# A change to a kernel

A Trainium2 kernel in raw Bass. Each change is traced through the code before it is run; then its result is given, and at the end why.

## The inputs

From the reference program:

~~~python
D_MODEL = 1024
BATCH = 1
SEQ = 256
DEPTH = 2
EPS = 1e-6
SB_HEADS = 8
SB_HEAD_DIM = D_MODEL // 16
SB_WIDTH = SB_HEADS * SB_HEAD_DIM
SB_BLOCK = 128
GLA_HEADS = 4
GLA_DV = D_MODEL // 8
GLA_DK = GLA_DV // 2
GLA_KW = GLA_HEADS * GLA_DK
GLA_VW = GLA_HEADS * GLA_DV
GLA_GATE_RANK = 16
GLA_GATE_NORM = 16.0
GLA_CHUNK = 64
AB_SPLITS = [SB_WIDTH, 2 * SB_WIDTH, 3 * SB_WIDTH,
             3 * SB_WIDTH + GLA_KW, 3 * SB_WIDTH + 2 * GLA_KW,
             3 * SB_WIDTH + 2 * GLA_KW + GLA_VW,
             3 * SB_WIDTH + 2 * GLA_KW + 2 * GLA_VW]
AB_IN = 3 * SB_WIDTH + 2 * GLA_KW + 2 * GLA_VW + GLA_GATE_RANK
AB_MIX = SB_WIDTH + GLA_VW
SGU_WIDTH = 2 * D_MODEL
SGU_GROUPS = 8
SGU_GROUP_DIM = SGU_WIDTH // SGU_GROUPS
SGU_CHUNK = 128
PEER_HEADS = 8
PEER_TOPK = 16
N_KEYS = 128
N_EXPERTS = N_KEYS * N_KEYS
PEER_QDIM = 256
PEER_QHALF = PEER_QDIM // 2
PEER_TOKEN_BLOCK = 128
kernel_name = "hybrid_sb_gla_sgu_peer"
_drawn_inputs = setup_inputs
def setup_inputs(seed: int = 0) -> dict:
    key = jax.random.key(seed)
    ks = jax.random.split(key, 20)
    n_even = (DEPTH + 1) // 2
    n_odd = DEPTH // 2
    nrm = jax.random.normal
    f32 = jnp.float32
    return {
        "x": nrm(ks[0], (BATCH, SEQ, D_MODEL), f32),
        "norm_mix": 1.0 + 0.02 * nrm(ks[1], (DEPTH, D_MODEL), f32),
        "norm_ffn": 1.0 + 0.02 * nrm(ks[2], (DEPTH, D_MODEL), f32),
        "ab_w_in": nrm(ks[3], (n_even, D_MODEL, AB_IN), f32) * D_MODEL ** -0.5,
        "ab_w_alpha2": nrm(ks[4], (n_even, GLA_GATE_RANK, GLA_KW), f32) * GLA_GATE_RANK ** -0.5,
        "ab_b_alpha2": 0.1 * nrm(ks[5], (n_even, GLA_KW), f32),
        "ab_gla_norm": 1.0 + 0.02 * nrm(ks[6], (n_even, GLA_VW), f32),
        "ab_w_out": nrm(ks[7], (n_even, AB_MIX, D_MODEL), f32) * AB_MIX ** -0.5,
        "c_w_in": nrm(ks[8], (n_odd, D_MODEL, 2 * SGU_WIDTH), f32) * D_MODEL ** -0.5,
        "c_v_norm": 1.0 + 0.02 * nrm(ks[9], (n_odd, SGU_WIDTH), f32),
        "c_w_spatial": nrm(ks[10], (n_odd, SGU_GROUPS, SGU_CHUNK, SGU_CHUNK), f32) * SGU_CHUNK ** -0.5,
        "c_b_spatial": 1.0 + 0.02 * nrm(ks[11], (n_odd, SGU_GROUPS, SGU_CHUNK), f32),
        "c_w_out": nrm(ks[12], (n_odd, SGU_WIDTH, D_MODEL), f32) * SGU_WIDTH ** -0.5,
        "peer_w_q": nrm(ks[13], (DEPTH, D_MODEL, PEER_HEADS * PEER_QDIM), f32) * D_MODEL ** -0.5,
        "peer_subkeys": nrm(ks[14], (DEPTH, PEER_HEADS, 2, N_KEYS, PEER_QHALF), f32) * PEER_QHALF ** -0.5,
        "peer_u": nrm(ks[15], (DEPTH, N_EXPERTS, D_MODEL), f32) * D_MODEL ** -0.5,
        "peer_v": nrm(ks[16], (DEPTH, N_EXPERTS, D_MODEL), f32) * PEER_HEADS ** -0.5,
        "final_norm": 1.0 + 0.02 * nrm(ks[17], (D_MODEL,), f32),
    }
def setup_inputs(seed=0):
    import zlib
    import numpy as np
    out = dict(_drawn_inputs(seed))
    spreads = {}
    factors = {}
    for name, (base, spread) in spreads.items():
        noise = np.random.default_rng([zlib.crc32(name.encode()), seed]).standard_normal(out[name].shape)
        drawn = base * np.exp(spread * noise) if base else spread * noise
        out[name] = __import__('jax').numpy.asarray(drawn.astype(out[name].dtype))
    for name, factor in factors.items():
        out[name] = (out[name] * factor).astype(out[name].dtype)
    return out
~~~

## The kernel

This version passes the check below. Parts that the changes do not touch are left out, as marked.

~~~python
import concourse.bass as bass
from concourse import mybir
from collections import namedtuple
from contextlib import ExitStack
P = 128
NBLK = 2
T = P * NBLK
D = 1024
KT = D // P
CH = 512
EPS = 1e-6
SBH, SBD = 8, 64
GH, GDK, GDV, GC = 4, 64, 128, 64
RANK = 16
GATE_NORM = 16.0
SGW, SGG, SGC = 2048, 8, 256
PH, TOPK, NK = 8, 16, 128
# ... lines 18 to 24 stand in the diff
PQ = 2 * PHEADS
WB = 4
BATCHES = 6
N_CONSTS = 2
# ... lines 29 to 35 stand in the diff
    return {"TRANSPOSE": lambda: 2 * len(args[0]), "PROJQK": lambda: 4, "PROJV": lambda: NBLK,
# ... lines 37 to 42 stand in the diff
TAKES = {"HTAKE": "TRANSPOSE", "QTAKE": "QPROD", "DTAKE": "QDOT", "QMORE": "QPROD", "ZMORE": "ZPROJ", "OMORE": "MIXO",
         "ZTAKE": "ZPROJ", "GTAKE": "MIXG", "TTAKE": "MIXT", "OTAKE": "MIXO"}
# ... lines 45 to 47 left out
def chunks_of(kind, args):
    if kind == "QPROD":
        layer, b, m, heads = args
        return int(layer == 1 or (b == 0 and not first_chunk_holds(layer, m)))
    if kind in ("GG", "GV"):
        return int(kind == "GG" and args[0] == 0)
    return {"PROJQK": 2, "PROJV": 1, "GQ": 1, "WOUT": 2, "ZPROJ": 1, "MIXO": 2}.get(kind, 0)
def in_batch(i):
    if i < 2:
# ... lines 57 to 62 stand in the diff
O_PIECES = 8
TK_PARTS = 6
def gather_with(layer, b, *schedules):
    behind = {}
    for step, stage in (entry for schedule in schedules for entry in schedule):
        behind.setdefault(step, []).append(stage)
    out, at = [("ACC", layer, b)], 0
    for step in range(STEPS):
        if step in behind or step + 1 == STEPS:
# ... lines 72 to 80 left out
def projected(at, layer, b, m, gap=2):
# ... lines 82 to 87 left out
    return out[:4] + [("GEXP", layer, b, hd)] + out[4:]
def ranked(at, layer, b, hd, gap=1):
# ... lines 90 to 96 stand in the diff
    out = [(0, ("QKEYS", 1))] if b == 0 else []
    out += [(1, ("ADD", 0, b))] + normed(1, "mix1", b) + [(4, ("TRANSPOSE", (b,), "mix1")), (6, ("HTAKE", (b,), "mix1"))]
    at = 7
    for j in (4, 5, 6, 7, 0, 1, 2, 3):
        out += [(at, ("ZPROJ", b, j))] + [(at + 2 * q, ("ZMORE", b, j, q)) for q in range(1, Z_PIECES)]
# ... lines 102 to 108 stand in the diff
        out += [(at, ("MIXO", b, n))] + [(at + 2 * q, ("OMORE", b, n, q)) for q in range(1, O_PIECES)]
        at += 2 * O_PIECES
        out += [(at, ("OTAKE", b, n))]
    out += normed(at, "ffn1", b) + [(at + 3, ("TRANSPOSE", (b,), "ffn1")), (at + 4, ("HTAKE", (b,), "ffn1"))]
# ... lines 113 to 128 left out
PLAN = ([("COLS",)] + normed_now("mix0", 0, 1) + transposed("mix0", 0, 1)
        + [("PROJQK",), ("STICKZ", 0), ("STICKZ", 1), ("SOFT", 0), ("LOG", 0), ("SOFT", 1), ("LOG", 1), ("PROJV",),
# ... lines 131 to 137 stand in the diff
        + scored(0, 0, 0, (1,)) + ranked_now(0, 0, 0)
        + [("LOG", 2, 3, 4, 5), ("DTAKE", 0, 0, 0, (1,)), ("STICKE", 2), ("STICKE", 3), ("STICKE", 4), ("STICKE", 5),
           ("GLAOUT", 1)]
        + gather_with(0, 0, parts_of_layer0())
        + gather_with(0, 1, trunk_for(0), rest_of_layer0())
# ... lines 143 to 149 stand in the diff
    bank = chunk = x_writes = 0
    banks, chunks = {}, {}
    for kind, *args in PLAN:
# ... lines 153 to 160 left out
        x_writes += kind in ("ADD", "OADD") or (kind == "OTAKE" and args[1] == 1)
BANKS = {}
QUERIES = {}
for _kind, _args, _at in walk():
# ... lines 165 to 171 stand in the diff
    ACT = mybir.ActivationFunctionType
    AX = mybir.AxisListType
    ctx = ExitStack()
    with ctx:
        def sb(name, shape, dt=f32):
            return ctx.enter_context(nc.sbuf_tensor(name, shape, dt))
        def sem(name):
            return ctx.enter_context(nc.semaphore(name))
# ... lines 180 to 182 left out
        mixT = sb("mixT", [P, KT, T])
        weights = sb("weights", [P, 2, KT, CH])
        ring = sb("ring", [P, SLOTS, 2 * D])
        z = sb("z", [P, 2 * SGW])
        scores = sb("scores", [P, 2 * PH * NK])
# ... lines 188 to 196 stand in the diff
        diag = sb("diag", [P, SLOTS, P])
        ident = sb("ident", [P, P])
        digits = sb("digits", [P, TOPK])
        w_alpha = sb("w_alpha", [RANK, GH * GDK])
        w_rank = sb("w_rank", [P, KT, RANK])
        squares = sb("squares", [P, 16])
        roots = sb("roots", [P, 2, 16])
        scale = sb("scale", [P, 16])
# ... lines 205 to 221 left out
        def slots(k, n=1):
            return ring[:, :, :].rearrange("p a b -> p (a b)")[:, k * D:(k + n) * D]
        first_chunk = z[:, :].rearrange("p (k n) -> p k n", n=CH)
        suffix = stick_masks[:, 0:2, :]
        before = stick_masks[:, 2, :]
        beyond = stick_masks[:, 3, :]
        gain_cols = consts[:, MIX_COLS:MIX_COLS + 2 * KT]
# ... lines 229 to 234 stand in the diff
        prob0 = slots(3).rearrange("p (j t) -> p j t", t=P)
        kin = slots(4)[:, 0:2 * T].rearrange("p (j t) -> p j t", t=T)
        kdz = slots(5)[:, 0:768].rearrange("p (c j t) -> p c j t", c=3, j=2)
        kd = slots(6)[:, 0:768].rearrange("p (c j t) -> p c j t", c=3, j=2)
        v_g = [slots(k)[:, 0:CH] for k in (7, 13)]
# ... lines 240 to 253 stand in the diff
        chunk_in = [sem(f"chunk_in{k}") for k in range(2)]
        half_used = sem("half_used")
        first_chunk_in = sem("first_chunk_in")
        out_full = sem("out_full")
# ... lines 258 to 267 stand in the diff
        sq_ready = sem("sq_ready")
        mean_ready = sem("mean_ready")
        root_ready = sem("root_ready")
        h_ready = sem("h_ready")
# ... lines 272 to 282 left out
        sums_full = sem("sums_full")
# ... lines 284 to 287 left out
        v_ready = sem("v_ready")
        row_in = [sem(f"row_in{k}") for k in range(SLOTS)]
# ... lines 290 to 295 left out
        def await_bank(eng, n):
            eng.wait_ge(full[n % WB], n // WB + 1)
            return work[n % WB]
        def claim_bank(eng, n):
            if n >= WB:
                eng.wait_ge(free[n % WB], n // WB)
            return work[n % WB]
# ... lines 303 to 305 left out
        def first_step(layer, b):
            return (2 * layer + b) * STEPS
# ... lines 308 to 311 left out
        def halves(bank, n=2):
            return bank[:, :].rearrange("p (j t) -> p j t", j=n)
        uv_rows = peer_uv.rearrange("l e d -> (l e) d")
        block = ctx.enter_context(nc.Block())
# ... lines 316 to 322 stand in the diff
            def load_chunk(n, src, used):
                if n >= 2:
# ... lines 325 to 334 stand in the diff
                if kind == "COLS":
                    for b in range(NBLK):
# ... lines 337 to 348 stand in the diff
                    sp.dma_start(w_rank[:, :, :], ab_w_rank).then_inc(consts_in, 16)
                elif kind == "PROJV":
                    load_chunk(chunk, ab_w_in[2], filled(bank + 1))
                elif kind == "GQ":
                    load_chunk(chunk, ab_w_in[3], filled(BANKS["GK",]))
                    for k in range(2):
                        sp.dma_start(gv_chunk[k], ab_w_in[4][:, k * KT // 2:(k + 1) * KT // 2, :]).then_inc(gv_chunk_in, 16)
# ... lines 356 to 360 left out
                elif kind == "GLAREAD" and args[0] == 0:
                    sp.wait_ge(*filled(bank))
                    sp.wait_ge(gla_states, 2)
                    sp.wait_ge(prob_ready, 2)
                    sp.dma_start(first_chunk, peer_w_q[0, 0]).then_inc(first_chunk_in, 16)
                elif kind == "SPATIAL":
                    sp.wait_ge(*filled(BANKS["SOUT", 1]))
                    sp.dma_start(spatialT[:, :, :], c_spatial).then_inc(spatial_in, 16)
                elif kind == "QKEYS":
# ... lines 370 to 386 stand in the diff
                    halves_used += 1
                    for kh in range(2):
                        load_chunk(chunk + kh, c_w_out[kh, args[1]],
                                   filled(bank) if kh else (half_used, halves_used))
                elif kind == "FINISH":
                    for n in range(2):
                        sp.wait_ge(h_ready, norms + n + 1)
                        sp.dma_start(out[0, (NBLK - 1) * P:, n * CH:(n + 1) * CH], h[:, NBLK - 1, n * CH:(n + 1) * CH])\
                            .then_inc(stored, 16)
                elif kind == "STORE":
                    sp.wait_ge(h_ready, norms)
                    sp.dma_start(out[0, args[0] * P:(args[0] + 1) * P, :], h[:, args[0], :]).then_inc(stored, 16)
            sp.wait_ge(stored, 16 * (NBLK + 1))
        @block.gpsimd
        def _(pool):
# ... lines 402 to 428 left out
            for kind, args, at in walk():
                bank, chunk = at.bank, at.chunk
                if kind == "CAUSAL":
                    pool.wait_ge(spatial_in, 16)
                    pool.affine_select(out=spatialT[:, :, :], in_=spatialT[:, :, :], compare_op=ALU.is_ge, fill=0.0, base=0,
                                       pattern=[[0, SGG], [1, P]], channel_multiplier=-1).then_inc(spatial_masked, 1)
                elif kind == "GS":
                    for b in range(NBLK):
                        n = bank + b
                        pool.wait_ge(free[n % WB], n // WB + 1)
# ... lines 439 to 442 left out
                elif kind == "GATHER":
                    layer, b, i0, i1 = args
                    for step in range(i0, i1):
                        t = first_step(layer, b) + step
# ... lines 447 to 461 stand in the diff
            seen = {"dve": 0, "norm": 0, "root": 0}
            def link(ins):
                links[0] += 1
                ins.then_inc(act_link, 1)
                act.wait_ge(act_link, links[0])
# ... lines 467 to 483 left out
            def take_hT(n, b):
                for half in range(2):
                    w = await_bank(act, n + half)
                    nc.scalar.activation(hT[:, half * 4:half * 4 + 4, b * P:(b + 1) * P], halves(w, 4), ACT.Copy)\
                        .then_inc(free[(n + half) % WB], 1)
            act.dma_start(w_alpha[:, :], ab_w_alpha2).then_inc(consts_in, 16)
            def stick_soft(batches):
# ... lines 491 to 497 left out
                for i in batches:
                    nc.scalar.activation(stick[i], stick[i], ACT.Ln, bias=1.0).then_inc(soft_ready, 1)
# ... lines 500 to 507 left out
            for kind, args, at in walk():
                bank, chunk = at.bank, at.chunk
                if kind == "PROJQK":
                    for j in range(2):
                        w = await_bank(act, bank + j)
                        nc.scalar.activation(qT[:, 2 * j:2 * j + 2, :], halves(w), ACT.Copy, scale=SBD ** -0.5)\
                            .then_inc(free[(bank + j) % WB], 1)
                    act.wait_ge(masks, N_MASKS)
                    w = halves(await_bank(act, bank + 3))
# ... lines 517 to 520 left out
                    last.then_inc(free[(bank + 3) % WB], 1)
# ... lines 522 to 525 left out
                elif kind == "PROJV":
                    for b in range(NBLK):
                        w = await_bank(act, bank + b)
                        nc.scalar.activation(v_sb[:, b, :], w[:, :], ACT.Copy).then_inc(free[(bank + b) % WB], 1)
                elif kind == "RANK":
                    w = await_bank(act, bank)
                    nc.scalar.activation(alphaT[:, :], w[0:RANK, 0:T], ACT.Copy).then_inc(free[bank % WB], 1)
                elif kind == "ALPHA":
                    w = await_bank(act, bank)
                    act.wait_ge(cols_in, 16)
# ... lines 536 to 539 left out
                    act.sem_inc(free[bank % WB], 1)
# ... lines 541 to 543 left out
                elif kind == "GQ":
# ... lines 545 to 547 left out
                    nc.scalar.activation(edec, t1, ACT.Exp, scale=1.0 / GATE_NORM).then_inc(act_out, 1)
                elif kind == "GV":
                    w = await_bank(act, bank)
                    nc.scalar.activation(v_g[args[0]], w[:, :], ACT.Copy).then_inc(free[bank % WB], 1)
                elif kind == "GG":
                    w = await_bank(act, bank)
                    nc.scalar.activation(gg[args[0]], w[:, :], ACT.Sigmoid).then_inc(act_out, 1)
                elif kind == "KD":
                    for k in range(2):
                        w = await_bank(act, bank + k)
                        n = 4 if k == 0 else 2
                        dst = kd[:, 2 * k:2 * k + n // 2].rearrange("p c j t -> p (c j t)")
                        nc.scalar.activation(dst, w[:, 0:n * P], ACT.Copy).then_inc(free[(bank + k) % WB], 1)
                elif kind == "GS":
                    for b in range(NBLK):
                        w = await_bank(act, bank + b)
                        nc.scalar.activation(scT[:, b], halves(w, GH), ACT.Copy).then_inc(free[(bank + b) % WB], 1)
                elif kind == "SOUT":
                    b = args[0]
                    w = await_bank(act, bank)
                    nc.scalar.activation(mixT[:, 0:4, b * P:(b + 1) * P], halves(w, 4), ACT.Copy).then_inc(free[bank % WB], 1)
                elif kind == "GLAOUT":
                    b = args[0]
                    w = await_bank(act, at.banks["GLAREAD", b])
# ... lines 572 to 577 left out
                elif kind == "NORM":
                    for b in args[1]:
# ... lines 580 to 585 stand in the diff
                elif kind == "QTAKE":
                    width = len(args[3]) * 2 * P
                    w = await_bank(act, bank)
                    nc.scalar.activation(queries[:, QUERIES[*args,], 0:width], w[:, 0:width], ACT.Copy).then_inc(free[bank % WB], 1)
                elif kind == "DTAKE":
                    layer, b, m, heads = args
                    width, at0 = len(heads) * 2 * NK, (m * PHEADS + heads[0]) * 2 * NK
                    w = await_bank(act, bank)
                    nc.scalar.activation(score_rows(layer, b)[:, at0:at0 + width], w[:, 0:width], ACT.Copy).then_inc(free[bank % WB], 1)
                elif kind == "GEXP":
                    act.wait_ge(gate_shifted, 1 + IDS_ORDER[tuple(args)])
                    g = head_of(gates, args[1], args[2])
                    nc.scalar.activation(g, g, ACT.Exp).then_inc(gate_exp, 1)
# ... lines 599 to 605 stand in the diff
                                                  scale=gates[:, b, step:step + 1]))
                        nc.scalar.activation(diag[:, k, :], ident[:, :], ACT.Copy, scale=gelus[:, k:k + 1])\
                            .then_inc(diag_ready, 1)
                elif kind == "FINISH":
                    b = NBLK - 1
                    act.wait_ge(rows_used, first_step(2, 0))
# ... lines 612 to 618 left out
                elif kind == "ZTAKE":
                    w = await_bank(act, bank)
                    cols = slice(args[1] * CH, (args[1] + 1) * CH)
                    nc.scalar.activation(z[:, cols], w[:, :], ACT.Gelu).then_inc(free[bank % WB], 1)
                elif kind == "VNORM":
                    for j in range(4, 8):
                        n = at.banks["ZPROJ", args[0], j]
                        act.wait_ge(free[n % WB], n // WB + 1)
# ... lines 627 to 633 left out
                elif kind == "TTAKE":
                    w = await_bank(act, bank)
                    nc.scalar.activation(mixT1[:, 4 * args[1]:4 * args[1] + 4, :], halves(w, 4), ACT.Copy)\
                        .then_inc(free[bank % WB], 1)
        @block.vector
        def _(dve):
# ... lines 640 to 642 left out
            def link(ins):
                links[0] += 1
                ins.then_inc(dve_link, 1)
                dve.wait_ge(dve_link, links[0])
# ... lines 647 to 649 left out
            def norm_mean():
# ... lines 651 to 653 left out
                nc.vector.tensor_scalar(roots[:, 0, k:k + 1], squares[:, k:k + 1], 1.0 / D, EPS, ALU.mult, ALU.add)\
                    .then_inc(mean_ready, 1)
            def norm_scale(b, name):
                k = seen["scale"]
# ... lines 658 to 670 stand in the diff
                for j in range(2):
                    for r in range(2):
                        rows = slice(64 * r, 64 * r + 64)
                        last = nc.vector.tensor_copy(kz[rows, 2 * j + r, :], w[rows, j, :])
                last.then_inc(free[n0 % WB], 1)
# ... lines 676 to 687 left out
            def gla_take(n, dst):
                w = await_bank(dve, n)
                link(nc.vector.tensor_copy(dst, w[:, :]))
                dve.sem_inc(free[n % WB], 1)
            def gla_silu(n, b):
                await_act()
                link(nc.vector.tensor_tensor(gg[b], gg[b], work[n % WB][:, :], ALU.mult))
                dve.sem_inc(free[n % WB], 1)
            def gla_gated():
# ... lines 697 to 702 left out
                for c in range(3):
                    cols = slice(c * GC, (c + 1) * GC)
# ... lines 705 to 709 left out
            def gla_carry(n0, chunks):
                for n, c in enumerate(chunks, n0):
                    w = await_bank(dve, n)
# ... lines 713 to 725 left out
                    dve.sem_inc(free[n % WB], 1)
            def gla_norm(n, b):
# ... lines 728 to 733 left out
                for hd in range(GH):
                    cols = slice(hd * GDV, (hd + 1) * GDV)
# ... lines 736 to 799 left out
            for kind, args, at in walk():
# ... lines 801 to 824 left out
                elif kind == "HTAKE" and args[1].startswith("mix"):
                    dve.wait_ge(cols_in, 16)
                    g0 = int(args[1] == "mix1") * KT
                    for n in range(bank, bank + 2 * len(args[0])):
                        half, b = (n - bank) % 2, args[0][(n - bank) // 2]
                        g = g0 + half * 4
                        w = await_bank(dve, n)
                        nc.vector.tensor_tensor(hT[:, half * 4:half * 4 + 4, b * P:(b + 1) * P], halves(w, 4),
                                                gain_cols[:, g:g + 4].unsqueeze(2).to_broadcast([P, 4, P]), ALU.mult)\
                            .then_inc(free[n % WB], 1)
                elif kind == "GLAOUT":
                    b = args[0]
                    gla_norm(at.banks["GLAREAD", b], b)
                    w = await_bank(dve, bank)
                    nc.vector.tensor_tensor(mixT[:, 4:8, b * P:(b + 1) * P], halves(w, GH),
                                            gla_cols.unsqueeze(2).to_broadcast([P, GH, P]), ALU.mult)\
                        .then_inc(free[bank % WB], 1)
# ... lines 842 to 856 left out
                elif kind == "TOPK":
# ... lines 858 to 861 left out
                    if part == 0:
                        n = scores_bank[layer, b, hd]
                        dve.wait_ge(free[n % WB], n // WB + 1)
# ... lines 865 to 879 left out
                        gate_norm(layer, b, hd)
# ... lines 881 to 888 stand in the diff
                            op0=ALU.mult, op1=ALU.add, accum_out=dots[:, k:k + 1]).then_inc(dots_done, 1)
                elif kind == "ADD":
                    layer, b = args
                    dve.wait_ge(rows_used, first_step(layer, b) + STEPS)
                    nc.vector.tensor_copy(x[:, b, 0:CH], acc[2 * b][:, :])
                    nc.vector.tensor_copy(x[:, b, CH:D], acc[2 * b + 1][:, :]).then_inc(x_ready, 1)
                elif kind == "FINISH":
                    b, k = NBLK - 1, LAST_COL
                    await_act()
                    link(nc.vector.tensor_tensor(squares[:, k:k + 1], squares[:, k:k + 1], squares[:, k + 1:k + 2], ALU.add))
                    nc.vector.tensor_scalar(roots[:, 0, k:k + 1], squares[:, k:k + 1], 1.0 / D, EPS, ALU.mult, ALU.add)\
# ... lines 900 to 910 stand in the diff
                    nc.vector.tensor_scalar(roots[:, 0, k:k + 1], squares[:, k:k + 1], 1.0 / SGW, EPS, ALU.mult, ALU.add)\
                        .then_inc(dve_out, 1)
                elif kind == "VSCALE":
                    b, half = args
                    k = VNORM_COL + b
# ... lines 916 to 926 stand in the diff
                    dve.wait_ge(free[n % WB], n // WB + 1)
                    w = await_bank(dve, bank)
# ... lines 929 to 932 left out
                    last.then_inc(free[bank % WB], 1)
                elif kind == "OTAKE":
                    b, n = args
                    w = await_bank(dve, bank)
                    xs = x[:, b, n * CH:(n + 1) * CH]
                    link(nc.vector.tensor_tensor(xs, xs, w[:, :], ALU.add))
                    dve.sem_inc(free[bank % WB], 1)
                    if n == 1:
                        dve.sem_inc(x_ready, 1)
        @block.tensor
        def _(pe):
# ... lines 944 to 946 left out
            def make_hT(n, b):
                seen["norm"] += 1
                pe.wait_ge(h_ready, seen["norm"])
                for half in range(2):
                    w = claim_bank(pe, n + half)
                    for c in range(4):
                        k = half * 4 + c
                        last = transpose(w[:, c * P:(c + 1) * P], h[:, b, k * P:(k + 1) * P])
                    last.then_inc(full[(n + half) % WB], 1)
            def fill_transposed(n, src):
                w = claim_bank(pe, n)
# ... lines 958 to 963 stand in the diff
            def wide(n, wt, cols, tiles=range(CH // P)):
                width = cols.stop - cols.start
                per = CH // width
                for i, t in enumerate(tiles):
# ... lines 968 to 973 left out
                    if i % per == per - 1 or i == len(tiles) - 1:
                        last.then_inc(full[(n + i // per) % WB], 1)
            def tall(n, chunk, src, b, q=0, pieces=1):
# ... lines 977 to 981 left out
                if q == pieces - 1:
                    last.then_inc(full[n % WB], 1)
            def query_tile(n, chunk, layer, b, m, heads, i=0):
# ... lines 985 to 994 left out
                if i == 2 * len(heads) - 1:
                    last.then_inc(full[n % WB], 1)
            def sgu_out(n, chunk, b, q=0):
# ... lines 998 to 1005 left out
                if q == O_PIECES - 1:
                    last.then_inc(full[n % WB], 1)
                elif q == O_PIECES // 2 - 1:
                    last.then_inc(half_used, 1)
            def gate_input(n):
# ... lines 1011 to 1014 left out
                last.then_inc(full[n % WB], 1)
            def gate_logits(n):
# ... lines 1017 to 1020 left out
                last.then_inc(full[n % WB], 1)
# ... lines 1022 to 1051 left out
            def gla_out(n, b):
# ... lines 1053 to 1055 left out
                for hd in range(GH):
                    cols = slice(hd * GDV, (hd + 1) * GDV)
# ... lines 1058 to 1085 left out
            def stick_out(n, b):
                pe.wait_ge(prob_ready, BATCHES if b else 2)
                w = claim_bank(pe, n)
                for j in range(4):
                    for r in range(2):
                        hd = 2 * j + r
                        rows, cols = slice(64 * r, 64 * r + 64), slice(hd * SBD, (hd + 1) * SBD)
# ... lines 1093 to 1098 left out
            for kind, args, at in walk():
# ... lines 1100 to 1117 left out
                elif kind == "GQ":
                    wide(bank, await_chunk(pe, chunk), slice(0, T), range(0, 2))
                elif kind == "GK":
                    wide(bank, await_chunk(pe, at.chunk - 1), slice(0, T), range(2, 4))
# ... lines 1122 to 1165 left out
                elif kind == "QDOT":
# ... lines 1167 to 1173 left out
                    last.then_inc(full[bank % WB], 1)
                elif kind == "ACC":
                    layer, b = args
                    pe.wait_ge(x_ready, at.x_writes)
                    for n in range(2):
                        nc.tensor.matmul(acc[2 * b + n][:, :], ident[:, :], x[:, b, n * CH:(n + 1) * CH],
                                         start=True, stop=True)
                elif kind == "GATHER":
# ... lines 1182 to 1188 stand in the diff
                                                    start=False, stop=True, skip_group_check=True)
                        last.then_inc(rows_used, 1)
                elif kind == "ZPROJ":
# ... lines 1192 to 1197 stand in the diff
                    pe.wait_ge(v_ready, 2 * b + 1 + k // 2)
                    w = claim_bank(pe, bank)
                    for g in (2 * k, 2 * k + 1):
                        last = nc.tensor.matmul(w[:, g % 2 * SGC:(g % 2 + 1) * SGC], spatialT[:, g, :],
                                                z[:, SGW + g * SGC:SGW + (g + 1) * SGC], start=True, stop=True)
                    last.then_inc(full[bank % WB], 1)
# ... lines 1204 to 1213 left out
def kernel(**inputs):
# ... lines 1215 to 1218 left out
    def chunks(w):
        k, n = w.shape
        return w.reshape(k // D, KT, P, n // CH, CH).transpose(0, 3, 2, 1, 4)
    i = inputs
    w_in = i["ab_w_in"][0]
# ... lines 1224 to 1237 stand in the diff
        "peer_keys": i["peer_subkeys"].transpose(0, 4, 1, 2, 3).reshape(2, P, 2 * PH, NK),
        "peer_uv": _np.concatenate([i["peer_u"], i["peer_v"]], axis=2),
    }
    nc = _bacc.Bacc("TRN2", target_bir_lowering=False, num_devices=1)
    arrays, args = {}, []
# ... lines 1243 to 1250 left out
~~~

## The check

Each version is built for the chip and then run in the instruction-level simulator with its race detector on. The run must end, and the outputs must be finite and agree with the reference within bounds. A version can fail by a data race, a semaphore race, a deadlock, NaN or inf, wrong values, a read of memory that it has not written, or a refusal by the build. The simulator fills memory that was never written with NaN and refuses most reads of bytes that still belong to an earlier tile.

## Change 1, to the kernel above

~~~diff
--- before.py
+++ after.py
@@ -18,7 +18,7 @@
 NE = PH * TOPK
 NEG = -1.0e30
 LOWEST = -3.0e38
-SLOTS = 8
+SLOTS = 10
 STEPS = NE
 PARTS = 4
 PHEADS = PH // PARTS
@@ -29,7 +29,9 @@
 N_MASKS = 14
 IDENT_MASKS = 2
 MIX_COLS, GLA_COLS, ALPHA_COLS, BIAS_COLS = 0, 2 * KT, 2 * KT + GH, 2 * KT + GH + 2
-N_COLS = BIAS_COLS + SGG
+GAIN_COLS = BIAS_COLS + SGG
+VNORM_COLS = GAIN_COLS + 3 * KT
+N_COLS = VNORM_COLS + SGW // P
 LAST_COL = 11
 VNORM_COL = 14
 def banks_of(kind, args):
@@ -37,6 +39,7 @@
             "RANK": lambda: 1, "ALPHA": lambda: 1, "GQ": lambda: 1, "GK": lambda: 1, "GG": lambda: 1, "GV": lambda: 1,
             "KD": lambda: 2, "GS": lambda: NBLK, "KV": lambda: 2 if args[0] == 0 else 1, "SOUT": lambda: 1,
             "GLAREAD": lambda: 1, "GLAOUT": lambda: 1,
+            "VEC": lambda: 2, "VVEC": lambda: 2,
             "QPROD": lambda: 1, "QDOT": lambda: 1,
             "ZPROJ": lambda: 1, "MIXG": lambda: 1, "MIXT": lambda: 1, "MIXO": lambda: 1,
             }.get(kind, lambda: 0)()
@@ -57,6 +60,7 @@
         return [(hd, 0, 0) for hd in range(4 * i, 4 * i + 4)]
     return [(hd, kb, 1) for hd in (2 * i - 4, 2 * i - 3) for kb in range(NBLK)]
 STICK_BANK = (0, 1, 2, 3, 0, 1)
+GAINS = ("ffn0", "ffn1", "final")
 ALL = tuple(range(PHEADS))
 TILES = 2 * PHEADS
 Z_PIECES = 4
@@ -90,7 +94,8 @@
     out = [(at + gap * part, ("TOPK", layer, b, hd, part)) for part in range(TK_PARTS)]
     return out[:4] + [(at + gap * 3, ("GEXP", layer, b, hd))] + out[4:]
 def normed(at, name, b):
-    return [(at, ("NORM", name, (b,))), (at + 1, ("NMEAN", name, b)), (at + 2, ("NSCALE", name, b))]
+    vec = [(at + 1, ("VEC", name, b))] if name in GAINS else []
+    return [(at, ("NORM", name, (b,)))] + vec + [(at + 1, ("NMEAN", name, b)), (at + 2, ("NSCALE", name, b))]
 def normed_now(name, *blocks):
     return [("NORM", name, blocks)] + [(part, name, b) for b in blocks for part in ("NMEAN", "NSCALE")]
 def trunk_for(b):
@@ -102,7 +107,8 @@
         at += 2 * Z_PIECES
         out += [(at - 1, ("ZTAKE", b, j))]
         if j == 7:
-            out += [(at, ("VNORM", b)), (at + 2, ("VMEAN", b)), (at + 3, ("VSCALE", b, 0)), (at + 4, ("VSCALE", b, 1))]
+            out += [(at, ("VNORM", b)), (at + 2, ("VMEAN", b)), (at + 2, ("VVEC", b, 0)), (at + 3, ("VSCALE", b, 0)),
+                    (at + 3, ("VVEC", b, 1)), (at + 4, ("VSCALE", b, 1))]
         elif j < 4:
             out += [(at - 2, ("MIXG", b, j)), (at, ("GTAKE", b, j)), (at + 1, ("MIXT", b, j)), (at + 3, ("TTAKE", b, j))]
     for n in range(2):
@@ -131,7 +137,7 @@
            ("RANK",), ("QKEYS", 0), ("STICKE", 0), ("ALPHA",), ("STICKE", 1), ("GQ",), ("GK",), ("GG", 0), ("KD",),
            ("GG", 1), ("GS",), ("GV", 0), ("WOUT",), ("SOUT", 0), ("KV", 0),
            ("OUT", 0, 0, 0), ("GLAREAD", 0), ("OUT", 0, 1, 0), ("GLAOUT", 0), ("STICKZ", 2), ("STICKZ", 3),
-           ("OUT", 0, 0, 1), ("OUT", 0, 1, 1), ("OADD", 0), *normed_now("ffn0", 0), ("GV", 1),
+           ("OUT", 0, 0, 1), ("OUT", 0, 1, 1), ("OADD", 0), ("VEC", "ffn0", 0), *normed_now("ffn0", 0), ("GV", 1),
            ("TRANSPOSE", (0,), "ffn0"), ("HTAKE", (0,), "ffn0")]
         + scored(0, 0, 0, (0,))[:-1] + [("KV", 1), ("QDOT", 0, 0, 0, (0,)), ("DTAKE", 0, 0, 0, (0,)),
            ("STICKZ", 4), ("STICKZ", 5), ("GLAREAD", 1), ("SOFT", 2, 3, 4, 5)]
@@ -143,7 +149,6 @@
         + gather_with(1, 0, parts_for(0), trunk_for(1))
         + gather_with(1, 1, [(1, ("ADD", 1, 0))], parts_for(1), normed(14, "final", 0) + [(16, ("STORE", 0))])
         + [("FINISH",)])
-GAIN_SLOT = {"ffn0": (0, 1), "ffn1": (1, 1), "final": (0, 2)}
 IDS_ORDER = {stage[1:]: k for k, stage in enumerate(s for s in PLAN if s[0] == "GEXP")}
 Place = namedtuple("Place", "bank chunk x_writes banks")
 def walk():
@@ -165,7 +170,7 @@
     BANKS[_kind, *_args] = _at.bank
     if _kind == "QPROD":
         QUERIES[*_args,] = len(QUERIES) % 3
-def trunk(nc, x_in, cols, gains, ab_w_in, ab_w_rank, ab_w_alpha2, ab_w_out, c_w_in, c_v_norm, c_spatial, c_w_out,
+def trunk(nc, x_in, cols, ab_w_in, ab_w_rank, ab_w_alpha2, ab_w_out, c_w_in, c_spatial, c_w_out,
           peer_w_q, peer_keys, peer_uv, out):
     f32, i32, u32 = mybir.dt.float32, mybir.dt.int32, mybir.dt.uint32
     ALU = mybir.AluOpType
@@ -188,9 +193,7 @@
         scores1 = sb("scores1", [P, 2 * PH * NK])
         stick_masks = sb("stick_masks", [P, 4, P])
         last_decay = sb("last_decay", [P, 2])
-        gain = sb("gain", [P, 2, D])
         consts = sb("consts", [P, N_COLS])
-        v_norm = sb("v_norm", [P, SGW])
         keysT = sb("keysT", [P, 2 * PH, NK])
         spatialT = sb("spatialT", [P, SGG, P])
         queries = sb("queries", [P, 3, CH])
@@ -229,6 +232,7 @@
         gla_cols = consts[:, GLA_COLS:GLA_COLS + GH]
         b_alpha = consts[:, ALPHA_COLS:ALPHA_COLS + 2]
         b_spatial = consts[:, BIAS_COLS:BIAS_COLS + SGG]
+        gain_final = scores1[:, 0:D]
         resets = slots(5)[:, 768:768 + T]
         kz = slots(0, 2).rearrange("p (j t) -> p j t", t=T)
         qT = slots(2).rearrange("p (j t) -> p j t", t=T)
@@ -240,14 +244,14 @@
         gg = [slots(k)[:, CH:2 * CH] for k in (7, 13)]
         prob1 = scores1[:, :].rearrange("p (j k t) -> p j k t", k=NBLK, t=P)
         v_sb = spatialT[:, :, :].rearrange("p a b -> p (a b)").rearrange("p (b n) -> p b n", b=NBLK)
-        gv_chunk = [tile[:, :].rearrange("p (k n) -> p k n", n=CH) for tile in (scores1, v_norm)]
+        gv_chunk = [tile.rearrange("p (k n) -> p k n", n=CH) for tile in (scores1[:, :], slots(16, 2))]
         qz = slots(11).rearrange("p (j t) -> p j t", t=T)
         state = slots(12)[:, 0:768].rearrange("p (c j t) -> p c j t", c=3, j=2)
         og = slots(14).rearrange("p (b n) -> p b n", b=NBLK)
         scT = slots(15).rearrange("p (b j t) -> p b j t", b=NBLK, j=GH)
         za, t1, la, bc = (scores[:, k * CH:(k + 1) * CH] for k in range(4))
         eb, enb, edec = (z[:, k * CH:(k + 1) * CH] for k in range(3))
-        stick = [z[:, 1536 + i * CH:1536 + (i + 1) * CH] for i in range(2)] + [v_norm[:, i * CH:(i + 1) * CH] for i in range(4)]
+        stick = [z[:, 1536 + i * CH:1536 + (i + 1) * CH] for i in range(2)] + [slots(18, 2)[:, i * CH:(i + 1) * CH] for i in range(4)]
         mixT1 = mixT[:, :, :].rearrange("p a b -> p (a b)").rearrange("p (k t) -> p k t", t=P)
         full = [sem(f"bank_full{k}") for k in range(WB)]
         free = [sem(f"bank_free{k}") for k in range(WB)]
@@ -258,10 +262,9 @@
         x_in_sem = [sem(f"x_in{b}") for b in range(NBLK)]
         consts_in = sem("consts_in")
         cols_in = sem("cols_in")
-        gain_in = [sem(f"gain_in{k}") for k in range(2)]
+        gain_kept = sem("gain_kept")
         spatial_in = sem("spatial_in")
         keys_in = sem("keys_in")
-        v_norm_in = sem("v_norm_in")
         masks = sem("masks")
         spatial_masked = sem("spatial_masked")
         x_ready = sem("x_ready")
@@ -316,7 +319,6 @@
         @block.sync
         def _(sp):
             norms = 0
-            norms_with = {}
             chunk_free = []
             def filled(n):
                 return full[n % WB], n // WB + 1
@@ -325,10 +327,6 @@
                     sp.wait_ge(*chunk_free[n - 2])
                 sp.dma_start(weights[:, n % 2, :, :], src).then_inc(chunk_in[n % 2], 16)
                 chunk_free.append(used)
-            def load_gain(name):
-                slot = GAIN_SLOT[name][0]
-                sp.dma_start(gain[:, slot, :], gains[("ffn0", "ffn1", "final").index(name)].partition_broadcast(P))\
-                    .then_inc(gain_in[slot], 16)
             halves_used = 0
             for kind, args, at in walk():
                 bank, chunk = at.bank, at.chunk
@@ -337,12 +335,7 @@
                         sp.dma_start(x[:, b, :], x_in[0, b * P:(b + 1) * P, :]).then_inc(x_in_sem[b], 16)
                     sp.dma_start(consts[:, :], cols).then_inc(cols_in, 16)
                 elif kind == "NORM":
-                    name = args[0]
-                    if name == "final" and name not in norms_with:
-                        sp.wait_ge(h_ready, norms_with["ffn0"])
-                        load_gain(name)
                     norms += len(args[1])
-                    norms_with[name] = norms
                 elif kind == "PROJQK":
                     for j in range(2):
                         load_chunk(chunk + j, ab_w_in[j], filled(bank + 2 * j + 1))
@@ -370,17 +363,12 @@
                     if args[0]:
                         sp.wait_ge(*filled(BANKS["QDOT", 0, 1, 0, ALL]))
                     sp.dma_start(keysT[:, :, :], peer_keys[args[0]]).then_inc(keys_in, 16)
-                    if args[0] == 0:
-                        load_gain("ffn0")
-                        load_gain("ffn1")
                 elif kind == "QPROD" and not first_chunk_holds(args[0], args[2]):
                     layer, b, m, heads = args
                     if layer == 1:
                         load_chunk(chunk, peer_w_q[layer, m], filled(bank))
                     elif b == 0:
                         load_chunk(chunk, peer_w_q[layer, m], filled(BANKS["QPROD", layer, 1, m, heads]))
-                elif (kind, *args) == ("VNORM", 0):
-                    sp.dma_start(v_norm[:, :], c_v_norm.partition_broadcast(P)).then_inc(v_norm_in, 16)
                 elif kind == "ZPROJ":
                     load_chunk(chunk, c_w_in[args[1]], filled(bank))
                 elif kind == "MIXO":
@@ -447,15 +435,17 @@
                         pool.wait_ge(experts_ready, 1 + IDS_ORDER[layer, b, step // TOPK])
                         if t == 0:
                             pool.wait_ge(scores_full, BATCHES)
-                        elif t == SLOTS // 2:
+                        elif t == 4:
                             n = BANKS["GLAOUT", 1]
                             pool.wait_ge(full[n % WB], n // WB + 1)
+                        elif t == 8:
+                            pool.wait_ge(sums_full, BATCHES)
                         if t >= SLOTS:
                             pool.wait_ge(rows_used, t - SLOTS + 1)
                         pool.indirect_dma_start(
-                            ring[:, step % SLOTS, :], None, uv_rows,
+                            ring[:, t % SLOTS, :], None, uv_rows,
                             bass.IndirectOffsetOnAxis(ap=experts[:, b, step:step + 1], axis=0))\
-                            .then_inc(row_in[step % SLOTS], 16)
+                            .then_inc(row_in[t % SLOTS], 16)
         @block.scalar
         def _(act):
             links = [0]
@@ -580,6 +570,12 @@
                         norm(b, at.x_writes)
                 elif kind == "NMEAN":
                     norm_root()
+                elif kind == "VEC" and args[0] == "final":
+                    for n in range(2):
+                        w = await_bank(act, bank + n)
+                        link(nc.scalar.activation(gain_final[:, n * CH:(n + 1) * CH], w[:, :], ACT.Copy))
+                        act.sem_inc(free[(bank + n) % WB], 1)
+                    act.sem_inc(gain_kept, 1)
                 elif kind == "HTAKE" and not args[1].startswith("mix"):
                     for k, b in enumerate(args[0]):
                         take_hT(bank + 2 * k, b)
@@ -599,7 +595,7 @@
                 elif kind == "GATHER":
                     layer, b, i0, i1 = args
                     for step in range(i0, i1):
-                        k = step % SLOTS
+                        k = (first_step(layer, b) + step) % SLOTS
                         act.wait_ge(dots_done, first_step(layer, b) + step + 1)
                         link(nc.scalar.activation(gelus[:, k:k + 1], dots[:, k:k + 1], ACT.Gelu))
                         link(nc.scalar.activation(gelus[:, k:k + 1], gelus[:, k:k + 1], ACT.Copy,
@@ -658,13 +654,24 @@
                 seen["scale"] += 1
                 dve.wait_ge(root_ready, k + 1)
                 link(nc.vector.reciprocal(scale[:, k:k + 1], roots[:, 1, k:k + 1]))
-                if name not in GAIN_SLOT:
+                if name not in GAINS:
                     nc.vector.tensor_scalar(h[:, b, :], x[:, b, :], scale[:, k:k + 1], None, ALU.mult).then_inc(h_ready, 1)
-                    return
-                slot, loads = GAIN_SLOT[name]
-                dve.wait_ge(gain_in[slot], 16 * loads)
-                nc.vector.scalar_tensor_tensor(h[:, b, :], x[:, b, :], scale[:, k:k + 1], gain[:, slot, :],
-                                               ALU.mult, ALU.mult).then_inc(h_ready, 1)
+                elif name == "final":
+                    dve.wait_ge(gain_kept, 1)
+                    nc.vector.scalar_tensor_tensor(h[:, b, :], x[:, b, :], scale[:, k:k + 1], gain_final,
+                                                   ALU.mult, ALU.mult).then_inc(h_ready, 1)
+                else:
+                    n = BANKS["VEC", name, b]
+                    for half in range(2):
+                        w = await_bank(dve, n + half)
+                        cols = slice(half * CH, (half + 1) * CH)
+                        last = nc.vector.scalar_tensor_tensor(h[:, b, cols], x[:, b, cols], scale[:, k:k + 1], w[:, :],
+                                                              ALU.mult, ALU.mult)
+                        if half == 0:
+                            last.then_inc(free[n % WB], 1)
+                    last.then_inc(h_ready, 1)
+                    dve.wait_ge(h_ready, k + 1)
+                    dve.sem_inc(free[(n + 1) % WB], 1)
             def take_keys(n0):
                 dve.wait_ge(masks, N_MASKS)
                 w = halves(await_bank(dve, n0))
@@ -881,8 +888,8 @@
                 elif kind == "GATHER":
                     layer, b, i0, i1 = args
                     for step in range(i0, i1):
-                        k = step % SLOTS
                         t = first_step(layer, b) + step
+                        k = t % SLOTS
                         dve.wait_ge(row_in[k], 16 * (t // SLOTS + 1))
                         nc.vector.tensor_tensor_reduce(
                             out=ring[:, k, 0:D], in0=ring[:, k, 0:D], in1=h[:, b, :], scale=1.0, scalar=0.0,
@@ -900,11 +907,10 @@
                         .then_inc(dve_out, 1)
                     await_act()
                     link(nc.vector.reciprocal(scale[:, k:k + 1], roots[:, 1, k:k + 1]))
-                    slot = GAIN_SLOT["final"][0]
                     for n in range(2):
                         cols = slice(n * CH, (n + 1) * CH)
                         nc.vector.scalar_tensor_tensor(h[:, b, cols], acc[2 * b + n][:, :], scale[:, k:k + 1],
-                                                       gain[:, slot, cols], ALU.mult, ALU.mult).then_inc(h_ready, 1)
+                                                       gain_final[:, cols], ALU.mult, ALU.mult).then_inc(h_ready, 1)
                 elif kind == "VMEAN":
                     k = VNORM_COL + args[0]
                     await_act()
@@ -916,11 +922,16 @@
                     if half == 0:
                         await_act()
                         link(nc.vector.reciprocal(scale[:, k:k + 1], roots[:, 1, k:k + 1]))
-                        dve.wait_ge(v_norm_in, 16)
-                    cols = slice(half * 2 * CH, (half + 1) * 2 * CH)
-                    v = z[:, SGW:2 * SGW][:, cols]
-                    nc.vector.scalar_tensor_tensor(v, v, scale[:, k:k + 1], v_norm[:, cols],
-                                                   ALU.mult, ALU.mult).then_inc(v_ready, 1)
+                    n = BANKS["VVEC", b, half]
+                    for i in range(2):
+                        w = await_bank(dve, n + i)
+                        v = z[:, SGW + (2 * half + i) * CH:SGW + (2 * half + i + 1) * CH]
+                        last = nc.vector.scalar_tensor_tensor(v, v, scale[:, k:k + 1], w[:, :], ALU.mult, ALU.mult)
+                        if i == 0:
+                            last.then_inc(free[n % WB], 1)
+                    last.then_inc(v_ready, 1)
+                    dve.wait_ge(v_ready, 2 * b + half + 1)
+                    dve.sem_inc(free[(n + 1) % WB], 1)
                 elif kind == "GTAKE":
                     b, k = args
                     n = at.banks["ZPROJ", b, k]
@@ -958,6 +969,15 @@
                 for c in range(4):
                     last = transpose(w[:, c * P:(c + 1) * P], src[:, c * P:(c + 1) * P])
                 last.then_inc(full[n % WB], 1)
+            def spread(n0, col):
+                pe.wait_ge(cols_in, 16)
+                for n in range(2):
+                    w = claim_bank(pe, n0 + n)
+                    for i in range(4):
+                        at = col + 4 * n + i
+                        last = nc.tensor.matmul(w[:, i * P:(i + 1) * P], consts[:, at:at + 1].to_broadcast([P, P]),
+                                                ident[:, :], start=True, stop=True)
+                    last.then_inc(full[(n0 + n) % WB], 1)
             def own_copies(n, count):
                 for k in range(n, n + count):
                     pe.wait_ge(free[k % WB], k // WB + 1)
@@ -1182,7 +1202,7 @@
                     layer, b, i0, i1 = args
                     for step in range(i0, i1):
                         pe.wait_ge(diag_ready, first_step(layer, b) + step + 1)
-                        k = step % SLOTS
+                        k = (first_step(layer, b) + step) % SLOTS
                         for n in range(2):
                             last = nc.tensor.matmul(acc[2 * b + n][:, :], diag[:, k, :],
                                                     ring[:, k, D + n * CH:D + (n + 1) * CH],
@@ -1192,6 +1212,10 @@
                     tall(bank, chunk, hT, args[0], 0, Z_PIECES)
                 elif kind == "ZMORE":
                     tall(bank, chunk, hT, args[0], args[2], Z_PIECES)
+                elif kind == "VEC":
+                    spread(bank, GAIN_COLS + GAINS.index(args[0]) * KT)
+                elif kind == "VVEC":
+                    spread(bank, VNORM_COLS + args[1] * KT)
                 elif kind == "MIXG":
                     b, k = args
                     pe.wait_ge(spatial_masked, 1)
@@ -1224,14 +1248,14 @@
     laid = {
         "x": i["x"],
         "cols": _np.concatenate([i["norm_mix"].reshape(2 * KT, P).T, i["ab_gla_norm"][0].reshape(GH, P).T,
-                                 i["ab_b_alpha2"][0].reshape(2, P).T, i["c_b_spatial"][0].T], axis=1),
-        "gains": _np.concatenate([i["norm_ffn"], i["final_norm"][None]], axis=0),
+                                 i["ab_b_alpha2"][0].reshape(2, P).T, i["c_b_spatial"][0].T,
+                                 i["norm_ffn"].reshape(2 * KT, P).T, i["final_norm"].reshape(KT, P).T,
+                                 i["c_v_norm"][0].reshape(SGW // P, P).T], axis=1),
         "ab_w_in": chunks(w_in[:, :6 * CH])[0],
         "ab_w_rank": w_in[:, 6 * CH:].reshape(KT, P, RANK).transpose(1, 0, 2),
         "ab_w_alpha2": i["ab_w_alpha2"][0],
         "ab_w_out": chunks(i["ab_w_out"][0])[0],
         "c_w_in": chunks(i["c_w_in"][0])[0],
-        "c_v_norm": i["c_v_norm"][0],
         "c_spatial": i["c_w_spatial"][0].transpose(2, 0, 1),
         "c_w_out": chunks(i["c_w_out"][0]),
         "peer_w_q": _np.stack([chunks(w)[0] for w in i["peer_w_q"]]),
~~~

### Trace

1. Hunks in order.
- Constants: SLOTS 8→10; consts gains 3*KT + SGW//P = 24 + 16 = 40 columns.
- `banks_of`: VEC and VVEC take two work banks each.
- `normed`: adds VEC at `at + 1` for ffn0, ffn1 and final. `trunk_for` adds VVEC 0 at `at + 2` and VVEC 1 at `at + 3`. PLAN adds one VEC before `normed_now("ffn0", 0)`.
- Buffers `gain` and `v_norm` go; `gain_final` lies over scores1[:, 0:D]; gv_chunk[1] moves to slots 16-17 and stick[2..5] to slots 18-19.
- Semaphores gain_in and v_norm_in go; gain_kept comes.
- SP loses the gain and v_norm loads. Pool indexes the ring by t % SLOTS and gets a wait at t == 8.
- ACT copies the final gain to SBUF. DVE multiplies by the gain from PSUM. PE gets `spread`.
- Host: the cols array is widened; gains and c_v_norm are dropped.

2. Host layout against `spread`. Column `GAIN_COLS + 8*g + k` holds gain[k*128 + p] for g = 0, 1 (norm_ffn) and 2 (final). The matmul gives out[m, j] = sum over p of consts[p, at]*ident[p, j] = consts[j, at], the same on every row m. Bank 0 takes k = 0..3 and bank 1 takes k = 4..7, so columns n*512 + i*128 + j agree with DVE's `cols`. For VVEC half 1 the start is VNORM_COLS + 8, its bank i holds elements 1024 + 512*i, and v starts at SGW + (2 + i)*512, so these agree. The `laid` order after the removals matches the new `trunk` signature. Values are right.

3. Operands. `scalar_tensor_tensor` reads x or z from SBUF and w from PSUM, one PSUM tensor, which VectorE is allowed. `spread` reads consts and ident from SBUF and writes 512 fp32, one bank. Space: 16 KiB leaves with gain and v_norm, 16 KiB comes with the ring, and diag adds 1 KiB with small columns; the total cannot be formed from the printed lines.

4. Ring addressing. t = 0 is slot 0, t = 9 is slot 9, t = 10 is slot 0 again after rows_used ≥ 1. At t = 128 the slot is 8, and row_in needs 16*(12 + 1): earlier uses of slot 8 are t = 8, 18, ..., 118, twelve of them, so the thirteenth fill matches. Pool, ACT, DVE and PE all use the same k.

5. Do the first gathers overwrite live bytes in slots 16-19? Gather t = 8 writes floats of slots 16-17, t = 9 of 18-19. Pool waits `sums_full, BATCHES` at t == 8. In PLAN, GV 1 precedes STICKE 2..5 on PE, and the Trainium skill's TensorE page says matmuls complete in program order; if the left-out STICKE lines post sums_full on the sum matmuls, that covers both the weights and the sticks. The increment itself is left out.

6. gain_final in scores1. ACT writes it at the final VEC, in the last gather. `score_rows` is left out, so whether layer 1 still ranks from scores1 stays open. DVE does wait `gain_kept, 1`, which ACT posts after both links.

7. Freeing of the new banks. First half: `then_inc(free[n % WB], 1)`. Second half: h_ready is posted, DVE waits `h_ready, k + 1`, then frees n + 1. Each earlier norm posts one h_ready, so k + 1 is exact. v_ready reaches 2*b + half + 1 after each VSCALE, which matches the wait and MIXG's wait.

8. Can PE always claim the two new banks? `claim_bank` waits `free[n % WB] >= n // WB`; with WB = 4, claiming n + 4 requires bank number n to have been released. For the ffn0 VEC in PLAN, the NORM, NMEAN and NSCALE follow with no other claim, so that one is safe.

9. The VVEC claims in `trunk_for(0)`. `at` starts at 7, and each j adds 2*Z_PIECES = 8. Tiles 4, 5, 6, 7 start at 7, 15, 23, 31. After j = 7, `at` = 39, giving VNORM 39, VMEAN 41, VVEC 0 at 41, VSCALE 0 at 42, VVEC 1 at 42, VSCALE 1 at 43. Then j = 0 adds ZPROJ at 39, ZMORE at 41, 43, 45, and ZTAKE at 46.
`gather_with` files stages by step in `behind` and walks steps upwards. PE therefore meets: ZPROJ(0,0), VVEC 0, ZMORE q = 1, VVEC 1, ZMORE q = 2, ZMORE q = 3.

10. Bank numbers, taking ZPROJ(0,0) = N and no claims from the other schedule: VVEC 0 = N+1, N+2; VVEC 1 = N+3, N+4. The second half of VVEC 1 has (N+4) % 4 = N % 4, the bank that still holds the unfinished ZPROJ tile. It waits for free[N % 4] ≥ N // 4 + 1.

11. Who gives that increment? Only ZTAKE(0,0) on ACT: `nc.scalar.activation(z[:, cols], w[:, :], ACT.Gelu).then_inc(free[bank % WB], 1)` after `await_bank`. That needs full[N % 4], which `tall` posts only under `if q == pieces - 1`, so at q = 3, the ZMORE of step 45. This instruction lies behind VVEC 1 (step 42) on the same PE queue. PE waits on ACT, and ACT waits on a matmul that PE has not reached: a cycle.

12. Could anything break the cycle? DVE's VSCALE 0 frees N+1 and N+2, which are other banks. VSCALE 1 needs N+4 full, so it stalls too. Claims by `rest_of_layer0` in between would only advance the counter and bring number N+4 up sooner, still with N unreleased before step 45. The Trainium skill's TensorE page lets only LDWEIGHTS be pulled ahead, matmuls stay in program order, and a PE wait holds what follows.
Did the base avoid this? Before, no claim of this kind stood between: the printed j = 0 span has just MIXG at 45 from this schedule, so N+4 came after the last piece was reached. The change adds four claims inside one tile's hold.

13. Other places: MIXO holds a bank over 16 steps, and ffn1's VEC follows the last OTAKE at the same `at`, so no MIXO tile is open in that schedule. The final VEC is read out by ACT at its own place.

14. Ranking: the cycle in step 11 is certain on every schedule and comes in the gather of layer 0, block 1, before the open question on scores1 in layer 1. The forecast is a hang: PE stuck claiming VVEC 1's second bank.

Verdict before the run: it deadlocks (chance of passing: 4 in 100).

### Result

The version deadlocked.

~~~text
DeadlockException: Deadlock detected!
simulate(): machine quiescent with 53 timeline(s) still parked — deadlock:
  core 0 I-10720: parked on SemWait { wait: SyncWait { sync_type: semaphore, id: 107, ant_name: Some("bank_free3"), wait_mode: sem_ge_imm, wait_value: Some(16), wait_reg: None }, receive_overhead_ns: 29 }
  core 0 I-1089: parked on SemWait { wait: SyncWait { sync_type: semaphore, id: 158, ant_name: Some("rows_used"), wait_mode: sem_ge_imm, wait_value: Some(172), wait_reg: None }, receive_overhead_ns: 8 }
  core 0 I-3993: parked on SemWait { wait: SyncWait { sync_type: semaphore, id: 154, ant_name: Some("dots_done"), wait_mode: sem_ge_imm, wait_value: Some(173), wait_reg: None }, receive_overhead_ns: 8 }
[cut]
~~~

## Trying a fix

Step 11 found it. The wait on `bank_free3` for 16 fits N = 63: VVEC 1's second bank, 67, waits for 63. `rows_used` 172 and `dots_done` 173 place the stall there; the rest is cut. VVEC needs banks outside the work ring: block b's idle `acc` pair.

~~~diff
--- before.py
+++ after.py
@@ -40,5 +40,5 @@
             "KD": lambda: 2, "GS": lambda: NBLK, "KV": lambda: 2 if args[0] == 0 else 1, "SOUT": lambda: 1,
             "GLAREAD": lambda: 1, "GLAOUT": lambda: 1,
-            "VEC": lambda: 2, "VVEC": lambda: 2,
+            "VEC": lambda: 2,
             "QPROD": lambda: 1, "QDOT": lambda: 1,
             "ZPROJ": lambda: 1, "MIXG": lambda: 1, "MIXT": lambda: 1, "MIXO": lambda: 1,
@@ -290,4 +290,5 @@
         prob_ready = sem("prob_ready")
         v_ready = sem("v_ready")
+        v_gain_full = sem("v_gain_full")
         row_in = [sem(f"row_in{k}") for k in range(SLOTS)]
         dots_done = sem("dots_done")
@@ -923,14 +924,10 @@
                         await_act()
                         link(nc.vector.reciprocal(scale[:, k:k + 1], roots[:, 1, k:k + 1]))
-                    n = BANKS["VVEC", b, half]
+                    dve.wait_ge(v_gain_full, 2 * b + half + 1)
                     for i in range(2):
-                        w = await_bank(dve, n + i)
                         v = z[:, SGW + (2 * half + i) * CH:SGW + (2 * half + i + 1) * CH]
-                        last = nc.vector.scalar_tensor_tensor(v, v, scale[:, k:k + 1], w[:, :], ALU.mult, ALU.mult)
-                        if i == 0:
-                            last.then_inc(free[n % WB], 1)
+                        last = nc.vector.scalar_tensor_tensor(v, v, scale[:, k:k + 1], acc[2 * b + i][:, :],
+                                                              ALU.mult, ALU.mult)
                     last.then_inc(v_ready, 1)
-                    dve.wait_ge(v_ready, 2 * b + half + 1)
-                    dve.sem_inc(free[(n + 1) % WB], 1)
                 elif kind == "GTAKE":
                     b, k = args
@@ -1216,5 +1213,14 @@
                     spread(bank, GAIN_COLS + GAINS.index(args[0]) * KT)
                 elif kind == "VVEC":
-                    spread(bank, VNORM_COLS + args[1] * KT)
+                    b, half = args
+                    if half == 1:
+                        pe.wait_ge(v_ready, 2 * b + 1)
+                    for n in range(2):
+                        for i in range(4):
+                            col = VNORM_COLS + half * KT + 4 * n + i
+                            last = nc.tensor.matmul(acc[2 * b + n][:, i * P:(i + 1) * P],
+                                                    consts[:, col:col + 1].to_broadcast([P, P]), ident[:, :],
+                                                    start=True, stop=True)
+                    last.then_inc(v_gain_full, 1)
                 elif kind == "MIXG":
                     b, k = args
~~~

VVEC no longer claims from the ring. ADD has copied block b's `acc` pair out before PE's mix1 transpose, and ACC overwrites it only after OTAKE raises `x_ready`. VVEC 1 waits for VSCALE 0 through `v_ready`; `v_gain_full` counts one per VVEC. One semaphore is added where three went and one came. The main risk left is `gain_final` over `scores1` if the left-out `score_rows` still uses it in layer 1. Chance of passing: 77 in 100.

The patched version passed the check.

The run confirms that the cycle is gone and that the check raises nothing on `gain_final` over `scores1`; the patched version was not run on a chip. The patch cures the fault. It gives up VVEC's place in the work ring, and with it VVEC 1's freedom to start before VSCALE 0 has read its banks, a wait that sharing the `acc` pair needs. That 63 is the ZPROJ tile rests partly on left-out schedules. That no left-out line uses block b's `acc` pair in that span rests on the run. Banks outside the ring are one way and not a need: VVEC 1 issued on PE after that tile's last ZMORE would not have closed this cycle either. The count of semaphores above leaves out `row_in`: SLOTS going from 8 to 10 adds two, so three came where three went, and the patch adds one more.

## Why change 1 failed

The rule comes from `claim_bank`: with WB = 4, a claim needs the number four before it released, so that release must not hang on a matmul queued behind the claim. Before the change VSCALE read `v_norm` from SBUF and claimed no bank. A chip would hang too (not run): the waits are the program's own, and the Trainium skill's hang page lists unsatisfiable semaphore waits as a cause.

The trace in hindsight. Step 11 decided it; steps 9 and 10 recount correctly.

Step 13 is false in "ffn1's VEC follows the last OTAKE at the same `at`": `normed` puts VEC at `at + 1`; its point about open MIXO tiles is unaffected. Step 3 is false in "writes 512 fp32, one bank" if it is read of a whole `spread`, which fills two such banks; each bank's share does fit. Step 1's list of semaphores omits the two that `row_in` gains.

Step 10 assumed no claims from `rest_of_layer0`, which is not printed; the message names neither the claiming stage nor the holder of the bank. Step 5's sums_full increment is also left out. The patched version leaves the code behind the doubts on the sticks and on scores1 as it was, and the simulator raised nothing there.

To carry over. When a change adds PSUM bank claims to a rotating pool, list each tile whose matmuls are spread over several schedule steps and count the claims queued on PE between its first and last piece; WB or more claims there close a cycle, and so does any claim whose awaited release depends in another way on a matmul queued behind it.
